# A change to a kernel

A Trainium2 kernel in Tile. Each change is traced through the code before it is run; then its result is given, and at the end why.

## The inputs

From the reference program:

~~~python
D_MODEL = 1024
BATCH = 1
SEQ = 512
DEPTH = 2
GRID_W = 64
CTX_LEN = 256
D_MIX = D_MODEL
F_GROUPS = 4
F_GROUP_DIM = 64
F_WIDTH = F_GROUPS * F_GROUP_DIM
MLA_HEADS = 8
QK_NOPE_DIM = 64
QK_ROPE_DIM = 32
V_HEAD_DIM = 64
MLA_WIDTH = MLA_HEADS * V_HEAD_DIM
Q_LORA_RANK = 256
KV_LORA_RANK = 128
CONV_WIDTH = D_MIX - F_WIDTH - MLA_WIDTH
CONV_KERNEL = 31
D_IN = F_WIDTH + Q_LORA_RANK + KV_LORA_RANK + QK_ROPE_DIM + 2 * CONV_WIDTH
SPLITS = (F_WIDTH,
          F_WIDTH + Q_LORA_RANK,
          F_WIDTH + Q_LORA_RANK + KV_LORA_RANK,
          F_WIDTH + Q_LORA_RANK + KV_LORA_RANK + QK_ROPE_DIM)
D_FF = 4 * D_MODEL
N_MOD = 6
ROPE_BASE = 10000.0
ROPE_AXIS_DIM = QK_ROPE_DIM // 2
ATTN_SCALE = (QK_NOPE_DIM + QK_ROPE_DIM) ** -0.5
Q_BLOCK = 128
EPS = 1e-6
kernel_name = "hybrid_fourier_mla_conformer_dit"
_drawn_inputs = setup_inputs
def setup_inputs(seed: int = 0) -> dict:
    key = jax.random.key(seed)
    ks = jax.random.split(key, 24)
    f32 = jnp.float32
    L = DEPTH
    def nrm(k, shape, scale):
        return jax.random.normal(k, shape, f32) * scale
    return {
        "x": nrm(ks[0], (BATCH, SEQ, D_MODEL), 1.0),
        "c": nrm(ks[1], (BATCH, D_MODEL), 1.0),
        "ctx": nrm(ks[2], (BATCH, CTX_LEN, D_MODEL), 1.0),
        "c_ctx": nrm(ks[3], (D_MODEL,), 1.0),
        "w_mod": nrm(ks[4], (L, D_MODEL, N_MOD * D_MODEL), 0.5 * D_MODEL ** -0.5),
        "b_mod": nrm(ks[5], (L, N_MOD * D_MODEL), 0.01),
        "norm1_g": 1.0 + nrm(ks[6], (L, D_MODEL), 0.05),
        "w_in": nrm(ks[7], (L, D_MODEL, D_IN), D_MODEL ** -0.5),
        "q_norm_g": 1.0 + nrm(ks[8], (L, Q_LORA_RANK), 0.05),
        "w_uq": nrm(ks[9], (L, Q_LORA_RANK, MLA_HEADS * (QK_NOPE_DIM + QK_ROPE_DIM)), Q_LORA_RANK ** -0.5),
        "kv_norm_g": 1.0 + nrm(ks[10], (L, KV_LORA_RANK), 0.05),
        "w_ukv": nrm(ks[11], (L, KV_LORA_RANK, MLA_HEADS * (QK_NOPE_DIM + V_HEAD_DIM)), KV_LORA_RANK ** -0.5),
        "w_fourier": nrm(ks[12], (L, F_WIDTH, F_WIDTH), F_WIDTH ** -0.5),
        "w_dw": nrm(ks[13], (L, CONV_KERNEL, CONV_WIDTH), CONV_KERNEL ** -0.5),
        "b_dw": nrm(ks[14], (L, CONV_WIDTH), 0.01),
        "conv_ln_g": 1.0 + nrm(ks[15], (L, CONV_WIDTH), 0.05),
        "conv_ln_b": nrm(ks[16], (L, CONV_WIDTH), 0.01),
        "w_pw2": nrm(ks[17], (L, CONV_WIDTH, CONV_WIDTH), CONV_WIDTH ** -0.5),
        "w_o": nrm(ks[18], (L, D_MIX, D_MODEL), D_MIX ** -0.5),
        "norm2_g": 1.0 + nrm(ks[19], (L, D_MODEL), 0.05),
        "w_mlp1": nrm(ks[20], (L, D_MODEL, D_FF), D_MODEL ** -0.5),
        "w_mlp2": nrm(ks[21], (L, D_FF, D_MODEL), D_FF ** -0.5),
        "final_norm_g": 1.0 + nrm(ks[22], (D_MODEL,), 0.05),
    }
def setup_inputs(seed=0):
    import zlib
    import numpy as np
    out = dict(_drawn_inputs(seed))
    spreads = {}
    factors = {'ctx': 5.358,
     'b_mod': 2.717,
     'norm1_g': 5.255,
     'q_norm_g': 8.0,
     'kv_norm_g': 8.0,
     'b_dw': 8.0,
     'conv_ln_g': 7.186,
     'conv_ln_b': 8.0}
    for name, (base, spread) in spreads.items():
        noise = np.random.default_rng([zlib.crc32(name.encode()), seed]).standard_normal(out[name].shape)
        drawn = base * np.exp(spread * noise) if base else spread * noise
        out[name] = __import__('jax').numpy.asarray(drawn.astype(out[name].dtype))
    for name, factor in factors.items():
        out[name] = (out[name] * factor).astype(out[name].dtype)
    return out
~~~

## The kernel

This version passes the check below. Parts that the changes do not touch are left out, as marked.

~~~python
import contextlib
import numpy as np
import concourse.bass as bass
import concourse.bacc as bacc
import concourse.tile as tile
from concourse import mybir
from concourse.bass_utils import run_bass_kernel_spmd
F32 = mybir.dt.float32
F32R = mybir.dt.float32r
BF16 = mybir.dt.bfloat16
AF = mybir.ActivationFunctionType
ALU = mybir.AluOpType
AX = mybir.AxisListType
PSUM = bass.MemoryType.PSUM
P = 128
D = 1024
KT = D // P
S = 512
C = 256
T = S + C
DEPTH = 2
H = 8
EPS = 1e-6
SCALE = 96.0 ** -0.5
DFF = 4096
TAPS = 31
PAD = TAPS // 2
HALF = S // 2 + 1
HCOL = HALF + 1
# ... lines 30 to 39 stand in the diff
               ("lng", 2), ("lnb", 2), ("wdw", 2 * TAPS)):
    for _l in range(DEPTH):
        _V[_n, _l] = (_nv, _w)
        _nv += _w
_V["gf", 0] = (_nv, 8)
_nv += 8
NV = _nv
POOL_TAPS = (12, 0)
EARLY_TAPS = (56, 60)
CONV_END = (6, 5)
ROWS = ("VVVVA", "VAVVA")
def body(tc, A, out):
    nc = tc.nc
    V, SC, PE, GP, SY = nc.vector, nc.scalar, nc.tensor, nc.gpsimd, nc.sync
    cnt = [0]
    def f(ap):
        return ap.bitcast(F32)
    def nm(s):
        cnt[0] += 1
        return f"{s}{cnt[0]}"
    def pool(name, **kw):
        cm = tc.tile_pool(name=nm(name), bufs=1, **kw)
        p = cm.__enter__()
        return p, lambda: cm.__exit__(None, None, None)
    cst, cst_close = pool("cst")
    wp, wp_close = pool("wp")
# ... lines 66 to 68 left out
    srow = dp.tile([1, 2, D], F32, name="srow")
    pvp = list(pool("pvp", space=PSUM))
    rot = [0]
    def ps():
        return psp.tile([P, 1024], F32, tag="ps", name=nm("ps"), bufs=2)
    def psb():
        return pvp[0].tile([P, 1024], F32, tag="pv", name=nm("pv"), bufs=1)
    def pst():
        return psp.tile([P, 512], F32, tag="tr", name=nm("tr"), bufs=2)
    def psr():
        rot[0] += 1
        return psb() if rot[0] % 3 == 0 else ps()
    def tmp(n=T):
        return tp.tile([P, T], F32, tag="t", name=nm("t"), bufs=4)[:, :n]
    def small(n):
        return tp.tile([P, 8], F32, tag="sm", name=nm("sm"), bufs=12)[:, :n]
# ... lines 85 to 90 left out
    mod = [[cst.tile([P, 48], F32, name=f"mod{l}{v}") for v in range(2)] for l in range(DEPTH)]
    av = [[cst.tile([P, 16], F32, name=f"av{l}{v}") for v in range(2)] for l in range(DEPTH)]
# ... lines 93 to 98 left out
    wcfg = {"raw": [(wp, 2)], "hl": [(wp, 2)], "i": 0}
    def load_w(src, n, dst=None, tag="hl", bufs=2):
        i = wcfg["i"]
        wcfg["i"] += 1
        rp, rb = wcfg["raw"][i % len(wcfg["raw"])]
        raw = rp.tile([P, 1024], F32, tag="raw", name=nm("raw"), bufs=rb)[:, :n]
        SY.dma_start(raw, src)
        if dst is None:
            dst, bufs = wcfg["hl"][i % len(wcfg["hl"])]
        w = dst.tile([P, 2, n], F32R, tag=tag, name=nm(tag), bufs=bufs)
        SC.activation(w[:, 0], raw, AF.Copy)
        GP.tensor_tensor(w[:, 1], raw, f(w[:, 0]), ALU.subtract)
        return w
    def mm(o, l, r, start, stop):
        PE.matmul(o, lhsT=l, rhs=r, start=start, stop=stop)
    def mm3(outs, whi, wlo, first, last):
        for o, ah, al in outs:
            mm(o, whi, ah, first, False)
            mm(o, whi, al, False, False)
        for o, ah, al in outs:
            mm(o, wlo, ah, False, last)
    def rstd_cols(sqs, nt, n):
        pt = pst()
        for t in range(nt):
            for i, sq in enumerate(sqs):
                mm(pt[:, 2 * t:2 * t + 2], sq[:, t * P:(t + 1) * P], ones, i == 0, i == len(sqs) - 1)
        var = small(nt)
        V.tensor_scalar(var, pt[:, 0:2 * nt:2], 1.0 / n, EPS, ALU.mult, ALU.add)
        rs = small(nt)
        GP.tensor_tensor(rs, var, mhalf[:, :nt], ALU.pow)
        return rs
    def bcast(rs, nt, pt):
        for t in range(nt):
            mm(pt[:, t * P:(t + 1) * P], rs[:, t:t + 1].to_broadcast([P, P]), ident, True, True)
        return pt
    def add_square(acc, src, first):
        if first:
            SC.activation(acc, src, AF.Square)
        else:
            s = tmp(acc.shape[-1])
            SC.activation(s, src, AF.Square)
            V.tensor_tensor(acc, acc, s, ALU.add)
    def set_a(l, w, v):
        V.scalar_tensor_tensor(av[l][v][:, 8 * w:8 * w + 8], mod[l][v][:, 24 * w + 8:24 * w + 16], 1.0,
                               vc("g1" if w == 0 else "g2", l), ALU.add, ALU.mult)
    segall = [(0, S, 0), (S, T, 1)]
    bg = []
    def tick():
        for g in list(bg):
            if next(g, 0) == 0:
                bg.remove(g)
    def norm_chain(xt, acc, seg, l, w, h):
        a, b, v = seg
        n = b - a
        rs = rstd_cols([q(a, b) for q in acc], n // P, D)
        yield 1
        bc = bcast(rs, n // P, pst())
        for k in range(KT):
            if k == KT // 2:
                yield 1
            t = tmp(n)
            V.scalar_tensor_tensor(t, xt(k, a, b), av[l][v][:, 8 * w + k:8 * w + k + 1], bc[:, :n],
                                   ALU.mult, ALU.mult)
            sh = mod[l][v][:, 24 * w + k:24 * w + k + 1]
            hi, lo = h(k, 0, a, b), h(k, 1, a, b)
# ... lines 164 to 203 stand in the diff
        rs = rstd_cols([q(a, b) for q in acc], n // P, D)
        yield 1
        bc = bcast(rs, n // P, pst())
        if a == 0:
            yield 1
        for k in range(KT):
            o = op.tile([P, n], F32, tag="o", name=nm("o"), bufs=8)
            V.scalar_tensor_tensor(o, xt(k, a, b), vc("gf", 0, k), bc[:, :n], ALU.mult, ALU.mult)
            SY.dma_start(out[:, k, a:b], o)
        yield 1
    def lin(ws, h, parts, hook=None):
        pts = [psr() for _ in ws]
        o0 = parts[0][0]
        for k in range(KT):
            for w, pt in zip(ws, pts):
                mm3([(pt[:, a - o0:b - o0], h(k, 0, a, b), h(k, 1, a, b)) for a, b, _ in parts],
                    w[:, 0, k * P:(k + 1) * P], w[:, 1, k * P:(k + 1) * P], k == 0, k == KT - 1)
            if hook is not None:
                hook(k)
        return pts
    def silu_(t, n):
        s = tmp(n)
        SC.activation(s, t, AF.Sigmoid)
        V.tensor_tensor(t, t, s, ALU.mult)
    def open_mods(nw):
# ... lines 229 to 238 stand in the diff
            V.tensor_tensor_reduce(j, w, c[:, v], 1.0, vc("bmod", l, g), ALU.mult, ALU.add, mod[l][v][:, g:g + 1])
    def start(h):
        cv = pool("cv", side="right")
        wk, wk_close = pool("wk", side="right")
        x0, x0_close = pool("x0", side="right")
        ws, ws_close = pool("ws", side="right")
        SY.dma_start(cpp, A["cpp"])
        silu_(cpp.rearrange("p a b -> p (a b)"), 2 * KT)
        xt = [x0.tile([P, T], F32, name=nm("x0")) for _ in range(KT)]
        acc = x0.tile([P, T], F32, name="sq0")
        bcs = x0.tile([P, T], F32, name="bcs")
        c = ws.tile([P, 2, D], F32, name="cb")
        for k in range(KT):
            SY.dma_start(xt[k][:, 0:S], A["x"][:, k, 0:S])
            add_square(acc[:, 0:S], xt[k][:, 0:S], k == 0)
            if k == 6:
                SY.dma_start(c, A["crow"].to_broadcast([P, 2, D]))
                for v in range(2):
                    for hf in range(2):
                        silu_(c[:, v, hf * 512:hf * 512 + 512], 512)
            if k == 3:
                SY.dma_start(vec, A["vec"])
                SY.dma_start(ident, A["ident"])
        SY.dma_start(srow, c[0:1])
        def row(a, b):
            n = b - a
            rs = rstd_cols([acc[:, a:b]], n // P, D)
            SC.activation(bcs[:, a:b], bcast(rs, n // P, pst())[:, :n], AF.Copy)
        def scale_x(k, v):
            a, b, _ = segall[v]
            if v or k in (0, 1, 2, 5):
                V.tensor_tensor(xt[k][:, a:b], xt[k][:, a:b], bcs[:, a:b], ALU.mult)
            else:
                with tc.issue_after(held[0]) if held[0] else contextlib.nullcontext():
                    GP.tensor_tensor(xt[k][:, a:b], xt[k][:, a:b], bcs[:, a:b], ALU.mult)
# ... lines 274 to 276 left out
        def put_h(k, v):
            a, b, _ = segall[v]
            m, hi, lo, hf = ms[k][v], h(k, 0, a, b), h(k, 1, a, b), xt[k][:, a:b]
            SC.activation(hf, hf, AF.Identity, bias=m[:, 0:1], scale=m[:, 2:3])
            SC.activation(hi, hf, AF.Copy)
            i = GP.tensor_tensor(lo, hf, f(hi), ALU.subtract).ins
            if v == 0:
                held[0] = i
        def put_mod(k, v, ww):
            m = ms[k][v]
            for i in range(2):
                j = ws.tile([P, D], BF16, tag="mj", name=nm("mj"), bufs=1)
                V.tensor_tensor_reduce(j, ww[i], c[:, v], 1.0, vc("bmod", 0, 8 * i + k), ALU.mult, ALU.add, m[:, i:i + 1])
            V.scalar_tensor_tensor(m[:, 2:3], m[:, 1:2], 1.0, vc("g1", 0, k), ALU.add, ALU.mult)
        pts = [ps(), ps(), psb(), pst()]
        dst = [pts[j // 2][:, j % 2 * 512:j % 2 * 512 + 512] for j in (0, 1, 2, 3, 6, 4, 5)]
        for k in range(KT):
            ms.append([x0.tile([P, 4], F32, name=nm("m0")) for _ in range(2)])
        def load_mod(k):
            ww[k] = []
            for i in range(2):
                ww[k].append(ws.tile([P, D], F32, tag="mw", name=nm("mw"), bufs=4))
# ... lines 299 to 338 left out
    def mixer(l, h, x_close, w0, ex_close, pag, cvp):
        last = l == DEPTH - 1
        nq = S if last else T
        seg = segall[:1] if last else segall
# ... lines 343 to 361 left out
        for ct in range(2):
            us.append([cv.tile([P, b - a + 2 * PAD], F32, name=nm("u")) for a, b, _ in seg])
# ... lines 364 to 366 left out
        def glu(ct, pa, pg, parts):
            o0 = parts[0][0]
# ... lines 369 to 376 left out
        def pair_ctx(js, pt):
            os = [pt[:, i * 512:i * 512 + C] for i in range(len(js))]
# ... lines 379 to 386 left out
        def kv_chain(sq, kg):
            rs = rstd_cols([sq], 6, P)
# ... lines 389 to 410 left out
        def q_chain(sqs):
            yield 1
            rs = rstd_cols(sqs, nq // P, 256)
# ... lines 414 to 422 left out
        def rope_key():
            raw = wp.tile([P, 1024], F32, tag="raw", name=nm("raw"), bufs=2)[:, :512]
            SY.dma_start(raw, A["wkr"][l])
            raw = raw.rearrange("p (k n) -> p k n", k=KT)
# ... lines 427 to 484 left out
        wcfg.update(raw=[(wp, 2)], hl=[(wp, 2)])
# ... lines 486 to 497 left out
        for t0 in range(0, ntok, 2):
            pt = psr()
            for t in range(t0, t0 + 2):
                o = pt[:, (t - t0) * 512:(t - t0) * 512 + 256]
                c0 = t * P
                for k in range(KT):
                    w = wz[k // 4]
                    r = slice((k % 4) * 256, (k % 4) * 256 + 256)
                    hi, lo = h(k, 0, c0, c0 + P), h(k, 1, c0, c0 + P)
# ... lines 507 to 510 left out
            src = pt.rearrange("p (t n) -> p t n", t=2)[:, :, 0:256]
# ... lines 512 to 518 left out
        def make_v():
            wv = kw.pop("v")
            for t in range(6):
# ... lines 522 to 527 left out
                if t % 2:
                    d, src = vt[:, t - 1:t + 1], pt.rearrange("p (t h n) -> p t h n", t=2, h=4)
                    SC.activation(d[:, :, :, 0], src, AF.Copy)
                    V.tensor_tensor(d[:, :, :, 1], src, f(d[:, :, :, 0]), ALU.subtract)
        def products(w, src, put):
            for cols in [[c] for c in w[2]] if pap else [w[2]]:
                o0 = cols[0][0]
                pt = pap[0].tile([P, 512], F32, tag="p1", name=nm("p1"), bufs=1) if pap else ps()
# ... lines 536 to 571 left out
        wf = wp.tile([P, 1024], F32, tag="raw", name=nm("wf"), bufs=2)[:, :512].rearrange("p (k n) -> p k n", k=2)
        SY.dma_start(wf, A["wf"][l])
        wab = []
        pt = psr()
# ... lines 576 to 578 left out
        for ab in range(2):
            w = unit().rearrange("p h n -> p (h n)")[:, :1024].rearrange("p (h k n) -> p h k n", h=2, k=2)
            src = pt[:, ab * 512:ab * 512 + 512].rearrange("p (k n) -> p k n", k=2)
# ... lines 582 to 585 left out
        for m in range(2):
            cs = slice(m * P, m * P + P)
            for t0, nt, tb, n, lst in ((0, 4, ztab, HCOL, abx),) + (() if last else ((4, 2, ctab, C, abc),)):
# ... lines 589 to 594 left out
                src = pt.rearrange("p (t n) -> p t n", t=2)[:, :, 0:n]
# ... lines 596 to 642 left out
        def conv_tail():
# ... lines 644 to 657 left out
            rs = rstd_cols(sqs, nq // P, 256)
# ... lines 659 to 686 left out
        at, at_close = pool("at")
# ... lines 688 to 715 left out
        def score(i):
# ... lines 717 to 719 left out
            k0 = ks[0][0]
            qc = slice(qt * P, qt * P + P)
            sc = ps() if k0 == 0 else pap[0].tile([P, 512], F32, tag="p1", name=nm("p1"), bufs=1)
# ... lines 723 to 732 left out
        def transposed(i):
# ... lines 734 to 736 left out
            k0 = keys(qt)[0][0] // P
            qc = slice(qt % 2 * P, qt % 2 * P + P)
            for ka, kb in ((0, 3), (3, 6)) if k0 == 0 else ((4, 6),):
# ... lines 740 to 742 left out
                src = tr[:, 0:(kb - ka) * P].rearrange("p (k q) -> p k q", q=P)
# ... lines 744 to 771 left out
        for i in range(nu + LAG):
# ... lines 773 to 791 left out
            if taps:
                with tc.issue_after(mark[0]):
# ... lines 794 to 798 left out
            if not taps and i == max(ic + 1, CONV_END[l]):
                bg.append(conv_tail())
            tick()
            if l == 0 and not cv_close and not gp:
                gp.extend(pool("gp", side="right"))
            if gp and i >= 12 and i % 6 == 0 and pieces:
                bg.append(gate_columns(pieces.pop(0)))
# ... lines 806 to 815 left out
    def unit():
        return hy.tile([P, 2, T], F32R, tag="y", name=nm("y"), bufs=KT)
    def h_of(tiles):
        return lambda k, hl, a, b: tiles[k][:, hl, a:b]
    h = h_of([unit() for _ in range(KT)])
    pag, cvp, w0, ex_close = start(h)
    x_close = None
    for l in range(DEPTH):
        last = l == DEPTH - 1
        nq = S if last else T
        whole = [(0, S, 0)] if last else [(0, S, 0), (S, T, 1)]
        parts = [(0, 256, 0), (256, 512, 0)] if last else whole
        Y = h_of(mixer(l, h, x_close, w0, ex_close, pag, cvp))
        if l == 0:
            rx, rx_close = pool("rx")
            acc = rx.tile([P, T], F32, name="acc")
            resx = [rx.tile([P, S], F32, name=f"resx{k}") for k in range(KT)]
            rc, rc_close = pool("rc")
            resc = [rc.tile([P, C], F32, name=f"resc{k}") for k in range(KT)]
            res = (resx, resc)
        wo = [load_w(A["wo"][l, m], 1024) for m in range(2)]
        if l == 0:
            def load_res(m):
                SY.dma_start(resx[m], A["x"][:, m, 0:S])
                SY.dma_start(resc[m], A["x"][:, m, S:T])
# ... lines 841 to 850 stand in the diff
            return resc[k][:, a - S:b - S] if a >= S else resx[k][:, a:b]
        sq_last, mark = {}, [None]
        sums = [lambda a, b: acc[:, a:b], lambda a, b, q=sq_last: q[a, b]]
        def update(pt, m, gate, cols, first, l=l):
            o0 = cols[0][0]
            for a, b, v in cols:
                r = res[v][m][:, a - S * v:b - S * v]
                mark[0] = V.scalar_tensor_tensor(r, pt[:, a - o0:b - o0],
                                                 mod[l][v][:, gate * 8 + m:gate * 8 + m + 1], r, ALU.mult, ALU.add).ins
                if first == "last":
                    sq_last[a, b] = tmp(b - a)
                    SC.activation(sq_last[a, b], r, AF.Square)
                elif first is not None:
                    add_square(acc[:, a:b], r, first)
        wo_mods = [24, 32, 25, 33, 26, 34, 27, 35, 28, 36, 29, 37, 30, 38, 31, 39]
        NW = KT - SPLIT[l]
        for m in range(KT):
            if m >= 2:
                wo.append(load_w(A["wo"][l, m], 1024))
                if l == 0:
                    load_res(m)
            cols = whole if m < NW else parts[:1]
            pt, = lin([wo[m]], Y, cols)
            update(pt, m, 2, cols, m == 0 if m < KT - 1 else "last")
            if mods:
                for _ in range(3 if m < NW else 1):
                    if wo_mods:
                        mod_group(modo, 0, wo_mods.pop(0))
        if mods:
            mwp_close()
# ... lines 881 to 896 stand in the diff
            w = wo[m] if m >= KT - nh else load_w(A["wo"][l, m], 1024)
            pt, = lin([w], Y, parts[1:])
            update(pt, m, 2, parts[1:], "last" if m == again[-1] else False)
            if i < 2:
                next(gens[0])
        next(gens[0], 0)
        bg.append(gens[1])
        hid = {}
        def put_hidden(ht, pt, cols):
            a, b = cols[0][0], cols[-1][1]
            r = tmp(b - a)
            SC.activation(r, pt[:, :b - a], AF.Relu)
            hf = tmp(b - a)
            mark[0] = V.scalar_tensor_tensor(hf, pt[:, :b - a], 0.0, r, ALU.max, ALU.mult).ins
            SC.activation(ht[:, 0, a:b], r, AF.Square)
            GP.tensor_tensor(ht[:, 1, a:b], hf, f(ht[:, 0, a:b]), ALU.subtract)
        todo = [(0, g) for g in range(40, 48)] + [(1, g) for g in range(48)] if mods else []
        def more_mods():
            if todo:
# ... lines 916 to 1062 stand in the diff
        else:
            for v in range(2):
                set_a(1, 0, v)
# ... lines 1066 to 1072 stand in the diff
            next(gens[1])
            next(gens[0])
            next(gens[1])
            op_close()
        wx_close()
        if mods:
            mods[2]()
        ml_close()
        wcfg.update(raw=[(wp, 2)], hl=[(wp, 2)], i=0)
        if not last:
            next(gens[0])
            bg.append(gens[1])
            x_close = rc_close
            cvp = pool("cv", side="right")
            ex, ex_close = pool("ex", side="right")
            wcfg.update(raw=[(wp, 2), (wp, 2), (ex, 1)], hl=[(wp, 2), (wp, 2), (ex, 1)], i=0)
            w0 = [load_w(A["wint"][i], 1024) for i in range(2)]
# ... lines 1090 to 1092 left out
def _hl(t):
# ... lines 1094 to 1096 left out
    hi = u.view(np.float32)
    return hi, (t - hi).astype(np.float32)
# ... lines 1099 to 1104 left out
def _dft_table(n, m):
    c, s = _dft(n, m)
    t = np.stack([np.stack(_hl(x)) for x in (c, s)])
    return t.reshape(2, 2, n // P, P, m).transpose(3, 2, 1, 0, 4)
def _constants():
# ... lines 1110 to 1121 left out
    r["tab"] = (np.stack([np.concatenate([one, tk]), np.concatenate([tk, one])], 1)
# ... lines 1123 to 1134 left out
def _cols(v):
    v = v.reshape(v.shape[:-1] + (v.shape[-1] // P, P))
    return np.moveaxis(v, -1, 0)
def _ktiles(w):
    k, n = w.shape
    return w.reshape(k // P, P, n).transpose(1, 0, 2).reshape(P, -1)
def _layout(i):
    r = dict(_constants())
    x = np.concatenate([i["x"][0], i["ctx"][0]]).T
    r["x"] = x.reshape(KT, P, T).transpose(1, 0, 2)
    cc = np.stack([i["c"][0], i["c_ctx"]])
    r["crow"] = cc.reshape(1, 2, D)
    wm = i["w_mod"]
    r["cpp"] = cc.reshape(2, KT, P).transpose(2, 1, 0)
    r["wmodg"] = wm[0, :, 2048:3072].reshape(KT, P, 4, 256).transpose(2, 1, 0, 3)
    r["wmodT"] = wm.transpose(0, 2, 1).reshape(DEPTH, 48, P, D)
    vec = np.zeros((P, NV), np.float32)
    def put(n, l, a):
        o, w = _V[n, l]
        vec[:, o:o + w] = a.reshape(P, w)
    for l in range(DEPTH):
# ... lines 1156 to 1158 left out
        put("wdw", l, i["w_dw"][l].reshape(TAPS, 2, P).transpose(2, 1, 0))
    put("gf", 0, _cols(i["final_norm_g"]))
    r["vec"] = vec
    wkr, winz, wuq, wkn, wv, wf, wpw, wo, w1, w2 = ([] for _ in range(10))
    sw = np.concatenate([np.arange(16, 32), np.arange(0, 16)])
    for l in range(DEPTH):
# ... lines 1165 to 1167 left out
        if l == 0:
            r["win0"] = np.concatenate(win, 1).reshape(KT, P, 7 * P)
        else:
            r["wint"] = np.stack([_ktiles(a) for a in win])
        wkr.append(_ktiles(np.concatenate([w[:, kr:kr + 32], w[:, kr + sw]], 1)))
        winz.append(np.stack([_ktiles(w[k * 512:k * 512 + 512, 0:256]) for k in range(2)]))
        u = i["w_uq"][l].reshape(256, H, 96)
        heads = []
        for h in range(H):
            no, ro, rs = u[:, h, :64], u[:, h, 64:], u[:, h, 64 + sw]
            heads.append(_ktiles(np.concatenate([no, ro, rs] if h % 2 == 0 else [ro, rs, no], 1)))
        wuq.append(np.stack(heads))
        kv = i["w_ukv"][l].reshape(P, H, P)
        wkn.append(kv[:, :, :64].reshape(P, 512))
        wv.append(np.stack([kv[:, 4 * p:4 * p + 4, 64:].reshape(P, 256) for p in range(2)]))
        wf.append(i["w_fourier"][l].reshape(2, P, 256).transpose(1, 0, 2))
        wpw.append(_ktiles(i["w_pw2"][l]))
# ... lines 1185 to 1197 stand in the diff
                 ("wpw", wpw), ("wo", wo), ("w1", w1), ("w2", w2)):
        r[n] = np.stack(v)
    return {k: np.ascontiguousarray(v, dtype=np.float32) for k, v in r.items()}
def kernel(**inputs):
    ins = _layout({k: np.asarray(v) for k, v in inputs.items()})
    nc = bacc.Bacc("TRN2", target_bir_lowering=False, num_devices=1)
    aps = {n: nc.dram_tensor(f"in_{n}", a.shape, F32, kind="ExternalInput").ap() for n, a in ins.items()}
    out = nc.dram_tensor("out_y", (P, KT, S), F32, kind="ExternalOutput").ap()
    with tile.TileContext(nc) as tc:
        body(tc, aps, out)
    r = run_bass_kernel_spmd(nc, [{f"in_{n}": a for n, a in ins.items()}], core_ids=[0])
    y = np.asarray(r.results[0]["out_y"])
    return np.ascontiguousarray(y.transpose(1, 0, 2).reshape(D, S).T)[None]
~~~

## The check

Each version is built for the chip and then run in the instruction-level simulator with its race detector on. The run must end, and the outputs must be finite and agree with the reference within bounds. A version can fail by a data race, a semaphore race, a deadlock, NaN or inf, wrong values, a read of memory that it has not written, or a refusal by the build. The simulator fills memory that was never written with NaN and refuses most reads of bytes that still belong to an earlier tile. Tile gives a tile its slot at its first write; tiles of one tag take their slots in the order in which the code first writes them, while other ready work may be reordered; a deadlock over slots is found when the kernel is built.

## Change 1, to the kernel above

~~~diff
--- before.py
+++ after.py
@@ -30,10 +30,10 @@
 FC = 4
 NCH = DFF // (FC * P)
 NPAIR = DFF // (2 * P)
-NPRE = 6
 SPLIT = (3, 3)
-WINO = (False, True)
-_PAIRED = [j + NPAIR * e for j in range(NPAIR) for e in range(2)]
+FIRST = (2, 4)
+LOW = ("PVPP", "PVPP")
+OPT = {}
 _V = {}
 _nv = 0
 for _n, _w in (("bmod", 48), ("g1", 8), ("g2", 8), ("qg", 2), ("kvg", 1), ("bdw", 2),
@@ -164,40 +164,6 @@
             SC.activation(hi, t, AF.Identity, bias=sh)
             V.scalar_tensor_tensor(lo, t, sh, f(hi), ALU.add, ALU.subtract)
         yield 1
-    anchor = [None, None]
-    def forms_chain(half, xt, acc, seg, l, fb, ft, keep):
-        a, b, v = seg
-        n = b - a
-        rs = rstd_cols([q(a, b) for q in acc], n // P, D)
-        yield 1
-        bc = bcast(rs, n // P, pst())
-        def scaled(k):
-            t = tmp(n)
-            V.scalar_tensor_tensor(t, xt(k, a, b), av[l][v][:, 8 + k:9 + k], bc[:, :n], ALU.mult, ALU.mult)
-            return t, mod[l][v][:, 24 + k:25 + k]
-        for k in range(KT) if half == 0 else ():
-            if k == 4:
-                yield 1
-            t, sh = scaled(k)
-            SC.activation(fb[k][:, 0], t, AF.Identity, bias=sh)
-            V.scalar_tensor_tensor(fb[k][:, 1], t, sh, f(fb[k][:, 0]), ALU.add, ALU.subtract)
-            GP.tensor_tensor(keep[:, k], f(fb[k][:, 0]), f(fb[k][:, 1]), ALU.add)
-        for kk in range(4) if half == 1 else ():
-            if kk:
-                yield 1
-            tt = f(unit()).rearrange("p h n -> p (h n)")[:, :5 * n].rearrange("p (t n) -> p t n", t=5)
-            b12 = tmp(n)
-            for k, d in ((kk, b12), (kk + 4, tt[:, 4])):
-                t, sh = scaled(k)
-                SC.activation(d, t, AF.Identity, bias=sh)
-            for d, x, y in ((0, b12, keep[:, kk]), (2, tt[:, 4], b12), (1, tt[:, 4], tt[:, 0]),
-                            (3, keep[:, kk + 4], tt[:, 1])):
-                V.tensor_tensor(tt[:, d], x, y, ALU.subtract)
-            anchor[0] = SC.activation(ft[kk][:, 0], tt, AF.Copy).ins
-            lo = (GP, V)[kk % 2].tensor_tensor(ft[kk][:, 1], tt, f(ft[kk][:, 0]), ALU.subtract).ins
-            if kk % 2 == 0:
-                anchor[1] = lo
-        yield 1
     def out_chain(xt, acc, seg, op):
         a, b, _ = seg
         n = b - a
@@ -229,10 +195,14 @@
         p, close = pool("bc")
         c = p.tile([P, 2, D], F32, name=nm("cb"))
         SY.dma_start(c, srow.to_broadcast([P, 2, D]))
-        return p, c, close, nw, p
+        return p, c, close, nw, None
     def mod_group(o, l, g, nv=2):
         p, c, _, nw, mp = o
-        w = mp.tile([P, D], F32, tag="mw", name=nm("mw"), bufs=nw)
+        if mp is None:
+            i = wcfg["i"]
+            wcfg["i"] += 1
+            mp, nw = wcfg["raw"][i % len(wcfg["raw"])]
+        w = mp.tile([P, D], F32, tag="mw" if mp is not wp and o[4] else "raw", name=nm("mw"), bufs=nw)
         SY.dma_start(w, A["wmodT"][l, g])
         j = p.tile([P, D], BF16, tag="mj", name=nm("mj"), bufs=1)
         for v in range(nv):
@@ -841,10 +811,10 @@
             load_res(0)
             load_res(1)
         ml, ml_close = pool("ml")
-        wcfg.update(raw=[(ml, 3)], hl=[(wp, 2)] if WINO[l] else [(ml, 2), (wp, 2)], i=0)
+        wcfg.update(raw=[(ml, 2), (wp, 2)], hl=[(ml, 2), (wp, 2)], i=0)
         mods = None
         if l == 0:
-            mods = open_mods(1)
+            mods = open_mods(0)
             mwp, mwp_close = pool("mwp")
             modo = mods[:3] + (4, mwp)
         def rescols(k, a, b):
@@ -881,16 +851,9 @@
         for v in range(len(whole)):
             set_a(l, 1, v)
         h2p, h2_close = pool("h2")
-        if WINO[l]:
-            n2 = nq // 2
-            kp, kp_close = pool("kp")
-            fb = [h2p.tile([P, 2, n2], F32R, name=nm("fb")) for _ in range(KT)]
-            ft = [h2p.tile([P, 2, 5, n2], F32R, name=nm("ft")) for _ in range(4)]
-            keep = kp.tile([P, KT, n2], F32, name=nm("keep"))
-            gens = [forms_chain(hf, rescols, sums, c, l, fb, ft, keep) for hf, c in enumerate(parts)]
-        else:
-            h2 = h_of([h2p.tile([P, 2, nq], F32R, name=nm("h2")) for _ in range(KT)])
-            gens = [norm_chain(rescols, sums, c, l, 1, h2) for c in parts]
+        h2t = [h2p.tile([P, 2, nq], F32R, name=nm("h2")) for _ in range(KT)]
+        h2 = h_of(h2t)
+        gens = [norm_chain(rescols, sums, c, l, 1, h2) for c in parts]
         nh = sum(b for _, b in wcfg["hl"])
         again = sorted(range(NW, KT), key=lambda m: m < KT - nh)
         for i, m in enumerate(again):
@@ -916,147 +879,185 @@
                 ll, g = todo.pop(0)
                 with tc.issue_after(mark[0]):
                     mod_group(mods, ll, g, 2 if ll == 0 or g < 16 else 1)
-        def phase_a(c, half):
-            ts = hid.setdefault(c, [])
-            if c + half == 0:
-                w2 = [load_w(A["w1"][l, j], 1024) for j in range(2)]
-                ts += [unit() for j in range(2)]
-                for i, p in enumerate(parts):
-                    pts = lin(w2, h2, [p], hook=(lambda k: tick() if k in (1, 4, 5) else None) if i == 0 else None)
-                    for j in range(2):
-                        put_hidden(ts[j], pts[j], [p])
-            while len(ts) < 2 * half + 2:
-                pt, = lin([load_w(A["w1"][l, c * FC + len(ts)], 1024)], h2, whole)
-                ts.append(unit())
-                put_hidden(ts[-1], pt, whole)
+        def first_pairs():
+            ws = [load_w(A["w1"][l, j], 1024) for j in range(FIRST[l])]
+            ts = [unit() for _ in range(FC)]
+            for i, (a, b, v) in enumerate(parts):
+                pts = [psr() for _ in range(0, len(ws), 2)]
+                os = [pts[j // 2][:, j % 2 * 512:j % 2 * 512 + b - a] for j in range(len(ws))]
+                for k in range(KT):
+                    for w, o in zip(ws, os):
+                        mm3([(o, h2(k, 0, a, b), h2(k, 1, a, b))], w[:, 0, k * P:k * P + P], w[:, 1, k * P:k * P + P],
+                            k == 0, k == KT - 1)
+                    if i == 0 and k in (1, 4, 5):
+                        tick()
+                for t, o in zip(ts, os):
+                    put_hidden(t, o, [(a, b, v)])
+            for j in range(len(ws), FC):
+                pt, = lin([load_w(A["w1"][l, j], 1024)], h2, whole)
+                put_hidden(ts[j], pt, whole)
                 more_mods()
-        def down(c, w, mi, cols):
-            pt = psr()
-            o0 = cols[0][0]
-            for k in range(FC):
-                r = slice(k * 256 + mi * P, k * 256 + mi * P + P)
-                ht = hid[c][k]
-                mm3([(pt[:, a - o0:b - o0], ht[:, 0, a:b], ht[:, 1, a:b]) for a, b, _ in cols],
-                    w[:, 0, r], w[:, 1, r], k == 0, k == FC - 1)
-            return pt
-        FORM = {1: lambda kk: (fb[kk][:, 0], fb[kk][:, 1]), 2: lambda kk: (fb[kk + 4][:, 0], fb[kk + 4][:, 1])}
-        for i, q in ((5, 0), (6, 1), (7, 2), (4, 3), (3, 4)):
-            FORM[i] = lambda kk, q=q: (ft[kk][:, 0, q], ft[kk][:, 1, q])
-        def block(src, eng=GP):
-            w = ml.tile([P, 2, 512], F32R, tag="hs", name=nm("hs"), bufs=4)
+            hid[0] = ts
+            while bg:
+                tick()
+        def down(c, jobs, cols):
+            o0, n = cols[0][0], cols[-1][1] - cols[0][0]
+            if n <= 512:
+                pts = [psr() for _ in range(0, len(jobs), 2)]
+                os = [pts[j // 2][:, j % 2 * 512:j % 2 * 512 + n] for j in range(len(jobs))]
+            else:
+                os = [psr()[:, :n] for _ in jobs]
+            for k0 in range(0, FC, 2):
+                for (w, mi), o in zip(jobs, os):
+                    for k in range(k0, k0 + 2):
+                        r = slice(k * 256 + mi * P, k * 256 + mi * P + P)
+                        ht = hid[c][k]
+                        mm3([(o[:, a - o0:b - o0], ht[:, 0, a:b], ht[:, 1, a:b]) for a, b, _ in cols],
+                            w[:, 0, r], w[:, 1, r], k == 0, k == FC - 1)
+            return os
+        n2 = nq // 2 if last else S // 2
+        ua, ub = slice(0, n2), slice(n2, 2 * n2)
+        ft = []
+        def make_forms(kk):
+            ra, rb, t, t3 = tmp(2 * n2), tmp(2 * n2), tmp(3 * n2), tmp(n2)
+            for x, hk in ((ra, h2t[kk]), (rb, h2t[kk + 4])):
+                GP.tensor_tensor(x, f(hk[:, 0, 0:2 * n2]), f(hk[:, 1, 0:2 * n2]), ALU.add)
+            t1, t2, t4 = (t[:, q * n2:q * n2 + n2] for q in range(3))
+            for d, x, y in ((t1, ra[:, ub], ra[:, ua]), (t3, rb[:, ub], ra[:, ub]), (t2, rb[:, ub], t1),
+                            (t4, rb[:, ua], t2)):
+                V.tensor_tensor(d, x, y, ALU.subtract)
+            for d, x in ((ft[kk][:, :, 0:3 * n2], t), (h2t[kk][:, :, ub], t3)):
+                SC.activation(d[:, 0], x, AF.Copy)
+                V.tensor_tensor(d[:, 1], x, f(d[:, 0]), ALU.subtract)
+        FORM = {1: lambda kk: (h2t[kk], ua), 2: lambda kk: (h2t[kk + 4], ua), 3: lambda kk: (h2t[kk + 4], ub),
+                4: lambda kk: (ft[kk], slice(2 * n2, 3 * n2)), 5: lambda kk: (ft[kk], ua),
+                6: lambda kk: (ft[kk], ub), 7: lambda kk: (h2t[kk], ub)}
+        def block(src, e):
+            n = src.shape[-1]
+            w = ml.tile([P, 2, 1024], F32R, tag="hl", name=nm("hl"), bufs=2)[:, :, :n]
             SC.activation(w[:, 0], src, AF.Copy)
-            eng.tensor_tensor(w[:, 1], src, f(w[:, 0]), ALU.subtract)
+            (V if e == "V" else GP).tensor_tensor(w[:, 1], src, f(w[:, 0]), ALU.subtract)
             return w
-        def load_pair(p, i):
-            raw = ml.tile([P, 2, 512], F32, tag="raw", name=nm("raw"), bufs=3)
-            SY.dma_start(raw, A["w1"][l, 2 * p + i].rearrange("p (k n) -> p k n", k=2))
-            return raw
+        def raw_w(src):
+            i = wcfg["i"]
+            wcfg["i"] += 1
+            p, b = wcfg["raw"][i % len(wcfg["raw"])]
+            w = p.tile([P, 1024], F32, tag="raw", name=nm("raw"), bufs=b)
+            SY.dma_start(w, src)
+            return w
         def product(i, w, o):
             for kk in range(4):
-                hi, lo = FORM[i](kk)
+                t, c = FORM[i](kk)
                 r = slice(kk * P, kk * P + P)
-                mm3([(o, hi, lo)], w[:, 0, r], w[:, 1, r], kk == 0, kk == 3)
+                mm3([(o, t[:, 0, c], t[:, 1, c])], w[:, 0, r], w[:, 1, r], kk == 0, kk == 3)
+        def plain(w, o):
+            for k in range(KT):
+                r = slice(k % 4 * P, k % 4 * P + P)
+                mm3([(o, h2(k, 0, S, T), h2(k, 1, S, T))], w[k // 4][:, 0, r], w[k // 4][:, 1, r], k == 0, k == KT - 1)
         def put(ht, src, r, a):
             n = r.shape[-1]
             SC.activation(ht[:, 0, a:a + n], r, AF.Square)
             GP.tensor_tensor(ht[:, 1, a:a + n], src, f(ht[:, 0, a:a + n]), ALU.subtract)
-        def relu2(s, parts):
+        def relu2(s, *parts):
             r = tmp(s.shape[-1])
             SC.activation(r, s, AF.Relu)
             mark[0] = V.scalar_tensor_tensor(s, s, 0.0, r, ALU.max, ALU.mult).ins
             for c, ht, a in parts:
                 put(ht, s[:, c], r[:, c], a)
-        def first_products(p, p1, s, pt):
-            raw = load_pair(p, 0)
-            pt.append(psr())
-            a, b = pt[-1][:, 0:n2], pt[-2][:, 512:512 + n2]
-            product(1, block(raw[:, 0]), a)
-            SC.activation(p1, a, AF.Copy)
-            product(2, block(raw[:, 1], V), b)
-            V.tensor_tensor(s, b, p1, ALU.add)
-        def pair(p, pre=None):
-            r1, r2 = load_pair(p, 0), load_pair(p, 1)
-            sw = ml.tile([P, 3, 512], F32, tag="sw", name=nm("sw"), bufs=1)
+        def pair(p):
+            q = len(parts) > 1 and not last
+            e = LOW[l]
+            r1, r2 = raw_w(A["w1"][l, 2 * p]), raw_w(A["w1"][l, 2 * p + 1])
+            sw = ml.tile([P, 2048], F32, tag="sw", name=nm("sw"), bufs=1)
+            s2, s1, s3, s4 = (sw[:, i * 512:i * 512 + 512] for i in range(4))
             ht = [unit(), unit()]
-            V.tensor_tensor(sw[:, 0], r2[:, 0], r2[:, 1], ALU.add)
-            V.tensor_tensor(sw[:, 1], sw[:, 0], r1[:, 0], ALU.subtract)
-            V.tensor_tensor(sw[:, 2], r1[:, 1], sw[:, 1], ALU.subtract)
-            V.tensor_tensor(r2[:, 0], r1[:, 0], r2[:, 0], ALU.subtract)
-            src = {1: (r1[:, 0], GP), 6: (sw[:, 1], V), 5: (sw[:, 0], GP), 7: (r2[:, 0], V), 2: (r1[:, 1], GP),
-                   3: (sw[:, 2], V), 4: (r2[:, 1], GP)}
-            at = {1: (0, 0), 7: (0, 1), 6: (1, 0), 2: (1, 1), 5: (2, 0), 3: (2, 1), 4: (3, 0)}
-            pt, o = {}, {}
-            p1, c11 = pre or (tmp(n2), tmp(n2))
-            uvw, s = tmp(3 * n2), tmp(3 * n2)
-            u, v, w = (uvw[:, q * n2:q * n2 + n2] for q in range(3))
-            c12, c21, c22 = (s[:, q * n2:q * n2 + n2] for q in range(3))
-            sums = [("u", 6, "p1", u, p1), ("w", 5, "u", w, u), ("c22", 7, "w", c22, w), ("v", 7, "u", v, u),
-                    ("c11", 2, "p1", c11, p1), ("c12", 3, "w", c12, w), ("c21", 4, "v", c21, v)]
-            done = {"p1", "c11"} if pre else set()
-            for i in ((1, 6, 5, 7, 2, 3, 4) if not pre else (6, 5, 7, 3, 4)):
-                ti, h = at[i]
-                if ti not in pt:
-                    pt[ti] = psr() if ti < 3 else pst()
-                o[i] = pt[ti][:, h * 512:h * 512 + n2]
-                product(i, block(*src[i]), o[i])
-                done.add(i)
-                if i == 1:
-                    SC.activation(p1, o[1], AF.Copy)
-                    done.add("p1")
-                for name, j, k, d, x in sums:
-                    if name not in done and j in done and k in done:
-                        V.tensor_tensor(d, o[j], x, ALU.add)
-                        done.add(name)
-                        if name == "c11":
-                            relu2(c11, [(slice(0, n2), ht[0], 0)])
-                if pre and len(done) == 4:
-                    relu2(c11, [(slice(0, n2), ht[0], 0)])
-            relu2(s, [(slice(0, n2), ht[0], n2), (slice(n2, 3 * n2), ht[1], 0)])
-            return ht
-        def phase_w(c, half):
-            if c + half == 0:
-                st = [f(unit()).rearrange("p h n -> p (h n)")[:, :6 * n2].rearrange("p (t n) -> p t n", n=n2)
-                      for _ in range(2)]
-                pt = [psr()]
-                for p in range(NPRE):
-                    pre[p] = [st[p // 3][:, p % 3 * 2 + q] for q in range(2)]
-                    first_products(p, *pre[p], pt)
-                    for _ in range((1, 2, 2, 0, 0, 0)[p]):
-                        tick()
-                while bg:
-                    tick()
-            p = 2 * c + half
-            hid.setdefault(c, []).extend(pair(p, pre.pop(p, None)))
-        pre = {}
-        phase = phase_w if WINO[l] else phase_a
-        phase(0, 0)
-        phase(0, 1)
-        if WINO[l]:
-            kp_close()
-        for c in range(NCH - 1):
+            hid.setdefault(p // 2, []).extend(ht)
+            ka, kb = slice(0, 512), slice(512, 1024)
+            wa = block(r1, e[0])
+            V.tensor_tensor(s1, r2[:, ka], r2[:, kb], ALU.add)
+            V.tensor_tensor(s2, s1, r1[:, ka], ALU.subtract)
+            wb = block(sw[:, 0:1024], e[1])
+            V.tensor_tensor(s3, r1[:, ka], r2[:, ka], ALU.subtract)
+            V.tensor_tensor(s4, r1[:, kb], s2, ALU.subtract)
+            wc = block(sw[:, 1024:2048], e[2])
+            wd = block(r2 if q else r2[:, kb], e[3])
+            p1, c11, uvw, s = tmp(n2), tmp(n2), tmp(3 * n2), tmp(3 * n2)
+            u, v, w = (uvw[:, i * n2:i * n2 + n2] for i in range(3))
+            c22, c12, c21 = (s[:, i * n2:i * n2 + n2] for i in range(3))
+            def two():
+                pt = psr()
+                return pt[:, 0:n2], pt[:, 512:512 + n2]
+            o1, o2 = two()
+            product(1, wa[:, :, ka], o1)
+            SC.activation(p1, o1, AF.Copy)
+            product(2, wa[:, :, kb], o2)
+            V.tensor_tensor(c11, o2, p1, ALU.add)
+            if q:
+                oc = pst()[:, 0:C]
+                plain([wa[:, :, ka], wa[:, :, kb]], oc)
+            o6, o5 = two()
+            product(6, wb[:, :, ka], o6)
+            V.tensor_tensor(u, o6, p1, ALU.add)
+            relu2(c11, (slice(0, n2), ht[0], 0))
+            if q:
+                put_hidden(ht[0], oc, segall[1:])
+            product(5, wb[:, :, kb], o5)
+            V.tensor_tensor(w, o5, u, ALU.add)
+            o7, o3 = two()
+            product(7, wc[:, :, ka], o7)
+            V.tensor_tensor(c22, o7, w, ALU.add)
+            V.tensor_tensor(v, o7, u, ALU.add)
+            product(3, wc[:, :, kb], o3)
+            V.tensor_tensor(c12, o3, w, ALU.add)
+            o4 = psr()
+            product(4, wd[:, :, kb if q else ka], o4[:, 0:n2])
+            V.tensor_tensor(c21, o4[:, 0:n2], v, ALU.add)
+            relu2(s, (slice(0, n2), ht[1], n2), (slice(n2, 2 * n2), ht[0], n2), (slice(2 * n2, 3 * n2), ht[1], 0))
+            if q:
+                plain([wd[:, :, ka], wd[:, :, kb]], o4[:, 512:512 + C])
+                put_hidden(ht[1], o4[:, 512:512 + C], segall[1:])
+            more_mods()
+            more_mods()
+        def load_down(c, mp):
+            return load_w(A["w2"][l, c, mp], 1024, wp)
+        def downs(c, mps, ws):
+            jobs = [(w, mi) for w in ws for mi in range(2)]
+            for (_, mi), mp, o in zip(jobs, [mp for mp in mps for _ in range(2)], down(c, jobs, whole)):
+                update(o, 2 * mp + mi, 5, whole, None)
+            more_mods()
+        first_pairs()
+        if last:
+            fm, fm_close = pool("fm")
+            ft += [fm.tile([P, 2, 3 * n2], F32R, name=nm("ft")) for _ in range(4)]
+        else:
+            ft += [unit() for _ in range(4)]
+        ws = [load_down(0, mp) for mp in range(2)]
+        for mp in range(4):
+            make_forms(mp)
+            downs(0, [mp], [ws[mp] if mp < 2 else load_down(0, mp)])
+        for c in range(1, NCH):
             for half in range(2):
-                wcfg["raw"] = [(ml, 3)]
-                phase(c + 1, half)
-                if WINO[l]:
-                    wcfg["raw"] = [(wp, 2)]
-                for mp in range(2 * half, 2 * half + 2):
-                    with contextlib.ExitStack() as st:
-                        if WINO[l] and c == 0 and mp < 2:
-                            for a in anchor:
-                                st.enter_context(tc.issue_after(a))
-                        w = load_w(A["w2"][l, c, mp], 1024)
-                    for mi in range(2):
-                        update(down(c, w, mi, whole), 2 * mp + mi, 5, whole, None)
-                    more_mods()
+                if half and not last and c < NCH - 1:
+                    ws = [load_down(c, mp) for mp in range(2)]
+                pair(2 * c + half)
+                if last and c > 1:
+                    for mp in range(2 * half, 2 * half + 2):
+                        downs(c - 1, [mp], [load_down(c - 1, mp)])
+            if not last and c < NCH - 1:
+                for mp in range(4):
+                    downs(c, [mp], [ws[mp] if mp < 2 else load_down(c, mp)])
+        if last:
+            fm_close()
         c = NCH - 1
         h2_close()
         wx, wx_close = pool("wx")
         w = load_w(A["w2"][l, c, 0], 1024, wp)
-        for mi in range(2):
-            update(down(c, w, mi, whole), mi, 5, whole, mi == 0)
+        for mi, o in enumerate(down(c, [(w, 0), (w, 1)], whole)):
+            update(o, mi, 5, whole, mi == 0)
         ws = [load_w(A["w2"][l, c, mp], 1024, wx, "wx", 3) for mp in range(1, 4)]
         for m in range(2, KT):
-            update(down(c, ws[m // 2 - 1], m % 2, parts[:1]), m, 5, parts[:1], "last" if m == KT - 1 else False)
+            o, = down(c, [(ws[m // 2 - 1], m % 2)], parts[:1])
+            update(o, m, 5, parts[:1], "last" if m == KT - 1 else False)
         if last:
             op, op_close = pool("op")
             gens = [out_chain(rescols, sums, p, op) for p in parts]
@@ -1066,7 +1067,8 @@
             h = h_of([unit() for _ in range(KT)])
             gens = [norm_chain(rescols, sums, p, 1, 0, h) for p in parts]
         for m in range(2, KT):
-            update(down(c, ws[m // 2 - 1], m % 2, parts[1:]), m, 5, parts[1:], "last" if m == KT - 1 else False)
+            o, = down(c, [(ws[m // 2 - 1], m % 2)], parts[1:])
+            update(o, m, 5, parts[1:], "last" if m == KT - 1 else False)
             if m in (4, 6):
                 next(gens[0])
         if last:
@@ -1185,13 +1187,7 @@
         w = i["w_o"][l].reshape(KT, P, D)[[0, 1, 2, 3, 4, 6, 7, 5]].reshape(D, D)
         wo.append(np.stack([_ktiles(w[:, m * P:(m + 1) * P]) for m in range(KT)]))
         a, b = i["w_mlp1"][l], i["w_mlp2"][l]
-        if WINO[l]:
-            w1.append(np.stack([a[:, m * P:(m + 1) * P].reshape(2, 4, P, P).transpose(0, 2, 1, 3).reshape(2, P, 512)
-                                for m in _PAIRED]).reshape(NPAIR, 2, 2, P, 512).transpose(0, 1, 3, 2, 4)
-                      .reshape(DFF // P, P, 1024))
-            b = b.reshape(DFF // P, P, D)[_PAIRED].reshape(DFF, D)
-        else:
-            w1.append(np.stack([_ktiles(a[:, m * P:(m + 1) * P]) for m in range(DFF // P)]))
+        w1.append(np.stack([_ktiles(a[:, m * P:(m + 1) * P]) for m in range(DFF // P)]))
         w2.append(np.stack([np.stack([_ktiles(b[c * 512:(c + 1) * 512, m * 256:(m + 1) * 256])
                                       for m in range(4)]) for c in range(NCH)]))
     for n, v in (("wkr", wkr), ("winz", winz), ("wuq", wuq), ("wkn", wkn), ("wv", wv), ("wf", wf),
~~~

### Trace

1. Hunks in order.
 a. Constants: `FIRST = (2, 4)`, `LOW`, `OPT` replace `NPRE`/`WINO`.
 b. `forms_chain` goes.
 c. `open_mods` returns `mp=None`, so `mod_group` takes a "raw" slot through `wcfg`.
 d. `ml` has raw 2 and hl 2. `open_mods(0)`.
 e. h2 becomes plain [P,2,nq] tiles in both layers, and `kp` goes.
 f. New `first_pairs`, `down`, `make_forms`, `block`, `raw_w`, `product`, `plain`, `pair`, `downs`, and a new main loop. Tags t, y, hl, raw, sw, ps/pv/tr, plus pool `fm`.
 g. Tail calls of `down` unpack lists.
 h. `w1`/`w2` use the plain layout in both layers.

2. Algebra. With A11=r1[ka], A12=r1[kb], A21=r2[ka], A22=r2[kb], sw holds S2=S1-A11, S1=A21+A22, S3=A11-A21, S4=A12-S2. `make_forms` gives T1=B12-B11, T3=B22-B12, T2=B22-T1, and t4=B21-T2, the negative of the usual T4, so `V.tensor_tensor(c21, o4[:, 0:n2], v, ALU.add)` has the right sign. c11=P1+P2, c12=P1+P6+P5+P3, c22=P1+P6+P5+P7, and c21=v+P4 with P4 built on t4. Slices of `s` go to (ht[1],256), (ht[0],256), (ht[1],0), which matches.

3. Overwritten h2. `make_forms` replaces columns 256:512 of h2t[0..3]. Is the plain form read later? `first_pairs()` finishes before it, and `plain` reads only `S, T`. Closed.

4. Layout. `_ktiles` gives [P, 8*128], so ka/kb are the two K halves. `hid.setdefault(p // 2, []).extend(ht)` puts blocks 4c..4c+3 in order, matching unpermuted `w2`.

5. PSUM. `os` pieces start at column 0 or 512 of a two-bank tile, so interleaved accumulation groups never share a bank. The 768-wide case splits 0:512 and 512:768. In `pair`, product 4 is in the first bank of o4 and the context product in the second. The Trainium skill's PSUM page says that a starting matmul clears the bits of the whole bank, and each group here has its own bank.

6. hl slots. wa and wb take both slots of `ml`; does `wc` hang? It needs wa or wb released; wa's release takes products 1, 2 and the context product. Those need only PSUM slots drained by earlier work and a tr slot. wd needs products 6 and 5, which need wb only. No cycle.

7. Tag t, four slots. First writes: p1, c11, uvw, r of `relu2(c11)`, the context r and hf, then s, then r, and in layer 0 the second context r and hf. At s, only uvw has to stay. `make_forms` uses exactly four, in written order. No cycle.

8. Tag y, eight slots. Layer 0: hid[0] 4 + ft 4; each later chunk reuses the four of the previous one after its `downs`. Tail: h tiles 0..3 are written at m=6 into slots freed by ft; tiles 4..7 come at the third `next`, after all `down` reads. Layer 1: ft sits in `fm`; two chunks fill eight, with hid[c-1] drained before the next chunk starts. Fits.

9. Space. Layer 0: ml 8+16+8=32 KiB against 12+16=28 before; bc 8+2=10 against 14 before: 42 both times. In bytes, 32768+10240=43008 against 28672+14336=43008. Layer 1: 32+32+24=88 KiB against 34+56+8=98.

10. Modulation columns. `todo` starts with (0,40)..(0,47), the gate that `update(o, 2 * mp + mi, 5, ...)` reads as `mod[l][v][:, gate * 8 + m:gate * 8 + m + 1]`, that is column 40+m. Each `more_mods()` pops one pair and `mod_group` writes the one column g. Is every column written before its read?
 - `first_pairs`, layer 0: `for j in range(len(ws), FC)` is j=2,3, so two calls: columns 40 and 41.
 - `make_forms(0)` makes no call. `downs(0, [0], ...)` reads 40 and 41, then one call writes 42.
 - `make_forms(1)` makes no call. `downs(0, [1], ...)` runs updates for m=2 (column 42, written) and m=3 (column 43). Column 43 is written only by the call at the end of this `downs`.
 - `downs(0, [2])` reads 44 and 45 with four columns done; `downs(0, [3])` reads 46 and 47 with five done.

11. Is 43 written elsewhere? `wo_mods` lists 24..39. `put_mod` writes separate m0 tiles for the first shift and scale. The printed `wmodg` source covers columns 2048:3072, groups 16..23. Initialisation near the `mod` allocation is left out, but it could not supply the right gate anyway. The old order made two calls in `phase(0, 1)`, two in `phase(1, 0)` and one after mp 0, so 40..44 stood before m=3. The removed interleaving carried that lead.

12. Could dependency tracking save it? It orders a later-traced write after an earlier-traced read, so the read of column 43 comes before its write on every schedule. Total calls: 2+4+28+24=58 for 56 groups, so the end count is enough; only the start is late.

13. Remaining places. `gens[1]` has three yields and the ticks at k=1,4,5 finish it before part 1 is multiplied. `block` operands for GpSimd are all in SBUF. The pools fm, h2, op, wx, bc, ml close in that order, nested.

14. Weighing. The certain fault is the gate read in chunk 0 of layer 0: `update` for m=3 takes `mod[0][v][:, 43:44]` before any printed line has written it. The bytes lie in the constant pool and hold the NaN fill. The forecast is a read of never-written memory.

Verdict before the run: it reads memory that it has not written, or goes out of bounds (chance of passing: 4 in 100).

### Result

The version read memory that it had not written, or went out of bounds.

~~~text
RuntimeError: Attempt to read data for sbuf tensor mod00_79 (id: 12) accessed memory that's uninitialized
~~~

## Trying a fix

Step 10 found this fault. The message's `mod00_79` is `mod[0][0]`, the tile whose gate column 43 `downs(0, [1], ...)` reads after only three `more_mods()` calls, hence columns 40 to 42. One extra call per `mp`, placed before its `downs`, restores the lead.

~~~diff
--- before.py
+++ after.py
@@ -1035,4 +1035,5 @@
         for mp in range(4):
             make_forms(mp)
+            more_mods()
             downs(0, [mp], [ws[mp] if mp < 2 else load_down(0, mp)])
         for c in range(1, NCH):
~~~

Before `downs(0, [mp], ...)` there are now 3 + 2*mp calls against 2*mp + 2 columns needed: 3, 5, 7, 9 against 2, 4, 6, 8. Layer 1 has an empty `todo`, so nothing changes there. The total of 62 calls covers 56 groups, and no tile is added to any pool's size. The raw rotation shifts inside the loop, but four extra calls leave its parity as before. The remaining risk is a new slot cycle or a numerical fault that the stop hid. Chance of passing: 85 in 100.

The patched version passed the check.

The run confirms that four more calls in chunk 0 of layer 0 keep each gate column ahead of its read, and that no race or wrong value was hidden behind the stop; the patched version was not run on a chip. The patch cures the fault and adds no wait except those of the earlier writes. It gives up no part of the change. By the same count, two calls at the head of `downs` would also supply the lead.

## Why change 1 failed

The deciding rule comes from the code: columns are produced in program order, two are consumed per mp, and Tile orders a later-written write after the earlier read. Each consumer therefore needs its producer calls in front of it in the code. Before the change, the phases of the following chunk supplied that lead: `phase(1, 0)` stood before the reads of mp 0, and `phase(1, 1)` between those of mp 1 and mp 2.

A chip would be harmed too: the scale would be whatever bytes that SBUF column held, so the residual would be wrong (not run).

The trace in hindsight. Step 10 decided it, and recounted it holds, as do the 58 calls of step 12, the five earlier calls of step 11 and the byte sums of step 9. Step 11 had to leave open the unprinted lines near the `mod` allocation; the message settles that they do not fill all the columns read. The forecast named the memory read and not merely a NaN, which the message confirms. The kernel was built, so the build found no deadlock over slots, as steps 6 to 8 held. The first run stopped on the read and left the algebra, layout and PSUM checks of steps 2 to 5 open; the patched version keeps those lines and passed, which bears them out.

To carry over. When a loop is reordered and a background producer is called piecemeal from inside it, count the producer calls made before each consumer from the first trip on; a sufficient total over the whole loop does not show that the early columns are written in time.
